# A change to a kernel

A Trainium2 kernel in raw Bass. Each change is traced through the code before it is run; then its result is given, and at the end why.

## The inputs

From the reference program:

~~~python
D_MODEL = 1024
BATCH = 1
SEQ = 256
DEPTH = 2
CONV_DIM = 512
CONV_WIDTH = 3
NSA_HEADS = 8
NSA_GROUPS = 2
HEADS_PER_GROUP = NSA_HEADS // NSA_GROUPS
HEAD_DIM = 64
ROT_DIM = HEAD_DIM // 4
ROPE_THETA = 500000.0
CMP_BLOCK = 32
CMP_STRIDE = 16
CMP_HIDDEN = 256
SLC_BLOCK = 64
N_SELECT = 16
WINDOW = 512
MEM_LEN = 256
MEM_HEADS = 4
MEM_HEAD_DIM = 128
D_FF = 2816
Q_BLOCK = 128
EPS = 1e-6
NEG = -1e30
BIG = 1e30
SPLIT_SIZES = (CONV_DIM, CONV_DIM, CONV_DIM, NSA_HEADS * HEAD_DIM, 6 * NSA_GROUPS * HEAD_DIM, 3 * NSA_HEADS, MEM_HEADS * MEM_HEAD_DIM, 3 * D_MODEL)
MIX_IN = 3 * CONV_DIM + NSA_HEADS * HEAD_DIM + 6 * NSA_GROUPS * HEAD_DIM + 3 * NSA_HEADS + MEM_HEADS * MEM_HEAD_DIM + 3 * D_MODEL
RMS_EPS = 1e-6
SSD_HEAD_DIM = 64
SSD_D_INNER = D_MODEL
SSD_HEADS = SSD_D_INNER // SSD_HEAD_DIM
SSD_GROUPS = 4
SSD_D_STATE = 128
SSD_CONV = 4
SSD_CHUNK = 256
SSD_CONV_DIM = SSD_D_INNER + 2 * SSD_GROUPS * SSD_D_STATE
DIL_HEAD_DIM = 64
DIL_HEADS_PER_GROUP = 8
def setup_inputs(seed=0):
    out = dict(first_inputs(seed))
    for name, value in second_inputs(seed + 1).items():
        if name != "x":
            out[name + "_2"] = value
    return out
def setup_inputs(seed=0):
    import zlib
    import numpy as np
    out = dict(_drawn_inputs(seed))
    spreads = {}
    factors = {'mem_norm': 6.194,
     'cmp_pos_k': 8.0,
     'cmp_k_b1': 31.362,
     'cmp_v_b1': 8.0,
     'even_conv_b_2': 8.0,
     'even_ssd_norm_w_2': 2.826,
     'even_q_norm_2': 8.0,
     'even_k_norm_2': 8.0,
     'odd_norm_w_2': 8.0,
     'odd_q_norm_2': 8.0,
     'odd_k_norm_2': 8.0}
    for name, (base, spread) in spreads.items():
        noise = np.random.default_rng([zlib.crc32(name.encode()), seed]).standard_normal(out[name].shape)
        drawn = base * np.exp(spread * noise) if base else spread * noise
        out[name] = jnp.asarray(drawn.astype(out[name].dtype))
    for name, factor in factors.items():
        out[name] = (out[name] * factor).astype(out[name].dtype)
    return out
~~~

## The kernel

This version passes the check below. Parts that the changes do not touch are left out, as marked.

~~~python
from contextlib import ExitStack
import concourse.bass as bass
import numpy as np
from concourse import mybir
F32 = mybir.dt.float32
F32R = mybir.dt.float32r
I32 = mybir.dt.int32
ALU = mybir.AluOpType
ACT = mybir.ActivationFunctionType
AX = mybir.AxisListType
P = 128
SEQ, NT = 256, 2
D, KD = 1024, 8
DEPTH = 2
FF = 2816
FT = FF // P
CONV, CF = 512, 4
HD = 64
NHEAD = 8
NCMP = SEQ // 16 - 1
ROT = 8
THETA = 500000.0
MAGIC = 1.5 * 2.0**23
SSD_H, DIL_H, MOBA_H = 16, 24, 16
EPS = 1e-6
NEG = -1e30
# ... lines 27 to 37 stand in the diff
AT_A = AT_C + C_CHUNKS
AT_B = AT_A + A_CHUNKS
AT_D = AT_B + B_CHUNKS
AT_GATE = AT_D + D_CHUNKS
AT_BRANCH = AT_GATE + GATE_CHUNKS
AT_OUT = AT_BRANCH + BRANCH_CHUNKS
AT_FFN2 = AT_OUT + OUT_CHUNKS
LAYER_CHUNKS = AT_FFN2 + FFN_CHUNKS
# ... lines 46 to 52 left out
AT_OO = AT_OA + ODD_A
CHUNKS = AT_OO + ODD_OUT
LAST_SLOT = (LAYER_CHUNKS - 1) % SLOTS
assert LAYER_CHUNKS % SLOTS == 0 and CHUNKS % SLOTS == 0
UNIT, HIGHS = CHUNK // 3, 6
AHEAD = 2
U_FFN1, U_A, U_B, U_GATE = (3 * at for at in (AT_FFN1, AT_A, AT_B, AT_GATE))
# ... lines 60 to 66 stand in the diff
LAYER_SPLIT = [*range(U_FFN1, U_FFN1 + N_FFN), *AB_UNITS, *GATE_UNITS, *BRANCH_UNITS, *range(U_FFN2, U_FFN2 + N_FFN)]
TAIL_SPLIT = [*range(U_EA, U_EA + N_EA), *range(U_EB, U_EB + N_EB), *range(U_OB, U_OB + N_OB),
              *range(U_OA, U_OA + N_OA)]
assert 3 * LAYER_CHUNKS % HIGHS == 0 and U_B % HIGHS == 0
PLACES = 4
def place(u):
    for kind, first, n in (("gate", U_GATE, N_GATE), ("branch", U_BRANCH, N_BRANCH)):
# ... lines 74 to 76 left out
def occupants(units, before):
    last = {place(u): n for n, u in zip(range(-HIGHS, 0), before)}
    free_at = []
    for n, u in enumerate(units):
        if place(u) not in last:
            last[place(u)] = units.index(u - place(u)[1]) - 1
        free_at.append(last[place(u)] + 1)
        last[place(u)] = n
    return free_at
LAYER_ROOM = occupants(LAYER_SPLIT, LAYER_SPLIT[-HIGHS:])
TAIL_ROOM = occupants(TAIL_SPLIT, LAYER_SPLIT[-HIGHS:])
BANKS = {"G": 2, "T": 2, "Y": 4}
# ... lines 89 to 95 stand in the diff
EVEN_UNITS = [("dil", h, 0) for h in range(8)]
ODD_UNITS = [("moba", h, 0) for h in range(MOBA_H)]
Y_STEPS = (7, 8, 10, 12)
LAG = {"mix": 2, "dil": 2, "moba": 2}
# ... lines 100 to 106 stand in the diff
        self.number = {}
    def add(self, ring, *name):
        self.number[name] = (ring, self.count[ring])
        self.count[ring] += 1
    def norm(self, name):
        for i in range(NT):
            for half in range(2):
# ... lines 114 to 117 left out
    def attention(self, tag, units):
        lag = LAG[tag]
        for s in range(len(units) + lag + 1):
            if s < len(units):
                for b in range(BRANCHES[units[s][0]]):
                    self.add("G", "S", tag, s, b)
            if tag == "mix":
                for n in gates_at(s):
                    self.add("G", "gate", *divmod(n, 3))
# ... lines 127 to 131 left out
    def ffn(self, f):
        self.norm(("ffn", f))
        for t in range(FT):
            self.add("G", "ff", f, t)
        self.four(("ffn_out", f))
def layer_jobs():
    j = Jobs()
    j.ffn(0)
    for h in range(4):
        j.add("G", "mk", h)
    j.norm("mix")
    for i in range(NT):
        j.add("Y", "mv", i)
    for kind, at in MIX_TILES:
        j.add("G", kind, at)
    for kind, at in ROPED:
        j.add("T", "rot", kind, at)
# ... lines 149 to 157 stand in the diff
        for b in range(3):
            j.add("G", "branch", m, b)
    j.four("mixed")
    j.ffn(1)
    assert all(j.count[r] % BANKS[r] == 0 for r in BANKS), j.count
    return j
def tail_jobs():
    j = Jobs()
    j.norm("even")
    for t in range(16):
        j.add("G", "xbc", t)
    for t in range(4):
        j.add("G", "eg", t)
# ... lines 171 to 179 left out
    for g in range(4):
        j.add("G", "cb", g)
# ... lines 182 to 184 left out
    for n in range(8):
        j.add("G", "decay", n)
# ... lines 187 to 190 left out
    j.norm("odd")
# ... lines 192 to 194 left out
    for t in range(8):
        j.add("G", "og", t)
# ... lines 197 to 201 left out
FRONT = Jobs()
FRONT.norm("mem")
LAYER, TAIL = layer_jobs(), tail_jobs()
CONST = {
    "ident": P, "inv": 1, "causal": 384, "dil0": 384, "dil1": 384, "dil2": 384, "reach": 384,
    "cmp_add": 2 * NCMP, "cmp_one": 2 * NCMP, "upto": P, "ones": P, "rotate": P,
# ... lines 208 to 214 stand in the diff
    "ge": KD, "go": KD, "gssd": KD, "cw": 64, "cb": 16, "dtb": SSD_H, "alog": SSD_H, "dskip": SSD_H,
    "qn_dil": HD, "kn_dil": HD, "qn_moba": HD, "kn_moba": HD,
}
def columns(table):
    at, found = 0, {}
    for name, n in table.items():
# ... lines 221 to 223 left out
def build(nc, weights, par, par2, const, posts, x_in, mem_in, pos_in, out):
    ctx = ExitStack()
    with ctx:
# ... lines 227 to 230 left out
        def bc(ap, axis, n):
            shape = list(ap.shape)
            shape.insert(axis, n)
            return ap.unsqueeze(axis).broadcast_to(shape)
        psum = ctx.enter_context(nc.psum_tensor("psum", [P, 8, 512], F32))
        FIRST_BANK = {"G": 0, "T": 2, "Y": 4}
        full = [sem(f"full{b}") for b in range(8)]
        free = [sem(f"free{b}") for b in range(8)]
        lay = [0]
        class Job:
            def __init__(self, *name, plus=0):
                part = FRONT if name in FRONT.number else LAYER if name in LAYER.number else TAIL
                ring, n = part.number[name]
                self.at = FIRST_BANK[ring] + n % BANKS[ring]
                self.bank = psum[:, self.at, :]
                before = 0
                if part is not FRONT:
                    before = lay[0] * (LAYER.count[ring] // BANKS[ring]) + FRONT.count[ring] // BANKS[ring]
                self.round = before + (n // BANKS[ring]) + plus
                self.full, self.free = full[self.at], free[self.at]
            def wait_empty(self, eng):
                eng.wait_ge(self.free, self.round + 1)
            def wait_full(self, eng):
                eng.wait_ge(self.full, self.round + 1)
            def wait_emptied(self, eng):
                eng.wait_ge(self.free, self.round + 2)
# ... lines 257 to 279 left out
        def high_part(eng, u, it=0):
            unit = Split(u, it)
            eng.wait_ge(w_full[unit.slot], unit.arrived)
            eng.wait_ge(h_room, unit.room)
            eng.activation(unit.high, unit.raw, ACT.Copy).then_inc(h_ready, 1)
# ... lines 285 to 307 left out
        def A(name):
            return pl[:, par_at[name][0]:par_at[name][1]]
        def A2(name):
            return p2[:, par2_at[name][0]:par2_at[name][1]]
        ident = C("ident")
# ... lines 313 to 344 left out
        sg = r1.take(KD * 3, SEQ)
# ... lines 346 to 354 left out
        hk, hv = r1.take(2, 2 * NCMP), r1.take(2, 2, 4, 32)
        kcT, vc = r1.take(2, NCMP), r1.take(2, HD)
        vtok, gate = r1.take(NT, 2 * P), r1.take(NT, 24)
# ... lines 358 to 366 left out
        usb, cu, cacc = s1.take(2, SEQ), s1.take(2, SEQ + 2), s1.take(2, SEQ)
# ... lines 368 to 370 left out
        flat = s2.take(2, 16, 2, NCMP)
# ... lines 372 to 409 left out
        w_used = [sem(f"w_used{s}") for s in range(SLOTS)]
# ... lines 411 to 495 left out
        def _(sp):
# ... lines 497 to 507 left out
            def round_of_slots(r):
                for s in range(SLOTS):
                    sp.wait_ge(w_used[s], r + (s == LAST_SLOT))
# ... lines 511 to 520 left out
        def _(pool):
# ... lines 522 to 529 left out
            def body():
                for j, slot in enumerate((0, 1, 0)):
# ... lines 532 to 535 left out
                    if j == 1:
                        pool.wait_ge(l_ready, Split(U_GATE).count - 1)
# ... lines 538 to 548 left out
        def _(pe):
            lay[0] = 0
            used = []
            def mm(bank, lhsT, rhs, start, stop, signal=None):
                ins = pe.matmul(bank, lhsT, rhs, start=start, stop=stop)
                if signal is not None:
                    ins.then_inc(signal, 1)
                elif used:
                    ins.then_inc(used.pop(0), 1)
            def turn(bank, tile, signal=None):
                ins = pe.transpose(bank, tile, ident)
                if signal is not None:
                    ins.then_inc(signal, 1)
                elif used:
                    ins.then_inc(used.pop(0), 1)
            def chunk(n, plus=0):
                pe.wait_ge(w_full[n % SLOTS], 16 * (chunk_round(n) + plus + 1))
                return ring[:, n % SLOTS, :]
# ... lines 567 to 599 left out
            def split_feature(job, u):
                job.wait_empty(pe)
                _, todo = split_tile(job, 0, u)
                for n, args in enumerate(todo):
                    products(*args, job.full if n == KD - 1 else None)
                used.append(h_room)
# ... lines 606 to 646 left out
            def attention(tag, units, q_of, k_of, v_of, extra=None):
# ... lines 648 to 661 left out
                def turns(s, branches):
                    pe.wait_ge(p_ready, base + s + 1)
                    for b in branches:
                        job = Job("PT", tag, s, b)
                        job.wait_empty(pe)
                        tiles = prob_tiles(units[s][0], s, b)
                        for n, tile in enumerate(tiles):
                            turn(job.bank[:, n * P:(n + 1) * P], tile, job.full if n == len(tiles) - 1 else None)
                def outputs(s):
# ... lines 671 to 675 left out
                    for b in range(BRANCHES[kind]):
# ... lines 677 to 682 left out
                        else:
                            v0, v1 = v_of(s, b)
                            todo.append((job.bank[half, 0:SEQ], v0, pt[:, 0:SEQ]))
                            todo.append((job.bank[half, P:SEQ], v1, pt[:, SEQ:3 * P]))
                    if kind == "nsa":
                        _, a, g = units[s]
                        rows = slice(32 * a, 32 * a + 32)
                        todo.append((job.bank[half, 0:SEQ], vc[rows, g, :], PcT[rows, g, :]))
                    for n, (o, v, p) in enumerate(todo):
                        mm(o, v, p, n == 0, n == len(todo) - 1, job.full if n == len(todo) - 1 else None)
# ... lines 693 to 703 left out
            def mixer(k):
                pe.wait_ge(hm_ready, lay[0] + 1)
                w = chunk(AT_C)
                for h in range(3):
                    feature_tile(Job("mk", h), w[:, h * MTILE:], hmT)
                used.append(w_used[AT_C % SLOTS])
                norm("mix", k)
                w = chunk(AT_C + 1)
                feature_tile(Job("mk", 3), w, hmT)
                jobs = [Job("mv", i) for i in range(NT)]
                for kk in range(KD):
                    if kk == 4:
                        used.append(w_used[(AT_C + 1) % SLOTS])
                        w = chunk(AT_C + 2)
                    at = (MTILE if kk < 4 else 0) + kk % 4 * 512
                    for i, job in enumerate(jobs):
                        if kk == 0:
                            job.wait_empty(pe)
# ... lines 722 to 727 stand in the diff
                parted(k - 1)
                turn_next = []
                def rotated():
                    if turn_next:
                        kind, at = turn_next.pop(0)
                        Job(kind, at).wait_emptied(pe)
                        job = Job("rot", kind, at)
                        job.wait_empty(pe)
                        pe.matmul(job.bank[:, 0:SEQ], C("rotate"), rope_in[:, ROPED.index((kind, at)), :],
# ... lines 737 to 743 stand in the diff
                        turn_next.append((kind, at))
                pe.wait_ge(l_ready, Split(U_B + N_B - 1).count)
                ws = [H_ring[:, 0:N_B * UNIT], ring_r[:, AT_B % SLOTS, :]]
                for i in range(NT):
                    job = Job("tok", i)
                    job.wait_empty(pe)
                    for kk in range(KD):
                        products(job.bank[:, 0:280], [h[:, i, kk, :] for h in (hH, hL)],
# ... lines 752 to 787 stand in the diff
                    job.wait_empty(pe)
                    for a in range(4):
                        at = a * 2 * NCMP
                        mm(job.bank[:, at:at + 2 * NCMP], rope_in[:, a, i * P:(i + 1) * P],
                           kcT.rearrange("p g n -> p (g n)"), True, True, job.full if a == 3 else None)
                def compressed_turned():
                    pe.wait_ge(cmp_p, lay[0] + 1)
                    job = Job("cmp_PT")
                    job.wait_empty(pe)
                    for g in range(2):
                        for i in range(NT):
                            turn(job.bank[:, g * SEQ + i * P:g * SEQ + (i + 1) * P],
                                 Pc[:, i, 4 * g:4 * g + 4, :].rearrange("p h n -> p (h n)"),
# ... lines 801 to 810 stand in the diff
                    kind, a, g = MIX_UNITS[s]
                    return qmT[:, a, :] if kind == "mem" else rope_out[g * HD:(g + 1) * HD, a, :]
                def k_of(s, b):
                    kind, a, g = MIX_UNITS[s]
                    return mkT[:, a, :] if kind == "mem" else rope_out[g * HD:(g + 1) * HD, 4 + b, :]
                def v_of(s, b):
                    kind, a, g = MIX_UNITS[s]
                    if kind == "mem":
                        return [mv[:, n, a * P:(a + 1) * P] for n in range(NT)]
                    at = b * P + g * HD
                    return [vtok[:, n, at:at + HD] for n in range(NT)]
                pe.wait_ge(rope_ready, (lay[0] + 1) * len(ROPED))
                all_emptied(pe, [(n, i) for n in ("tok", "mv") for i in range(NT)]
                            + [(n, h) for n in ("qm", "mk") for h in range(4)])
                attention("mix", MIX_UNITS, q_of, k_of, v_of, gates)
                for m in range(KD):
                    for b in range(3):
# ... lines 828 to 834 left out
                        for kk in range(4):
                            at = n % 2 * 512 + kk * P
                            products(job.bank[:, 0:SEQ], [w[:, at:at + P] for w in (unit.high, unit.low)],
                                     [y[:, 4 * b + kk, :] for y in (yH, yL)],
                                     kk == 0, kk == 3, job.full if kk == 3 else None)
                        if n % 2:
                            used.append(h_room)
                        if n % 6 == 5:
                            used.append(w_used[(AT_BRANCH + n // 6) % SLOTS])
                project("mixed", AT_OUT, KD, mergedT, lambda kk: pe.wait_ge(merged, KD * lay[0] + kk + 1))
            def project(name, at, k, lhs, before):
                jobs = [Job(name, j) for j in range(4)]
# ... lines 847 to 861 left out
            def token_blocks(name, blocks, at):
                for c in range(blocks):
                    jobs = [Job(name, c, i) for i in range(NT)]
# ... lines 865 to 1006 left out
        def _(act_):
            lay[0] = 0
            own = Own(act_, sem("act_own"), ACT_OWN)
# ... lines 1010 to 1069 left out
            def copy(job, dst, src, func=ACT.Copy, **kw):
                job.wait_full(act_)
                act_.activation(dst, src, func, **kw).then_inc(job.free, 1)
            def attention(tag, units, extra=None):
                base = unit_base(tag)
                def exps(s):
# ... lines 1076 to 1079 left out
                    for n, ((a, b), c) in enumerate(todo):
                        p = scores_of(kind, s)[:, a:b]
                        ins = act_.activation(p, p, ACT.Exp, bias=nmx[:, s % 2, c:c + 1],
                                              scale=scale, accum_out=sm[:, s % 2, c:c + 1])
                        if n == len(todo) - 1:
                            ins.then_inc(exp_done, 1)
# ... lines 1086 to 1103 left out
            def mixer(k):
                def memory_keys(h):
                    job = Job("mk", h)
                    copy(job, mkT[:, h, :], job.bank[:, 0:SEQ])
                memory_keys(0)
                norm(k, tiles=[0])
                memory_keys(1)
                norm(k, tiles=[1])
                memory_keys(2)
                norm_parts("mix")
                for u in AB_UNITS[:HIGHS]:
                    high_part(act_, u)
# ... lines 1116 to 1119 left out
                for i in range(NT):
                    job = Job("mv", i)
                    copy(job, mv[:, i, :], job.bank)
                for n, (kind, at) in enumerate(MIX_TILES):
                    if 1 <= n < len(AB_UNITS) - HIGHS + 1:
                        high_part(act_, AB_UNITS[n + HIGHS - 1])
                    job = Job(kind, at)
                    if kind == "u":
                        copy(job, usb[:, at % 2, :], job.bank[:, 0:SEQ])
                    elif (kind, at) in ROPED:
                        copy(job, rope_in[:, ROPED.index((kind, at)), :], job.bank[:, 0:SEQ])
                    elif kind == "qm":
                        copy(job, qmT[:, at, :], job.bank[:, 0:SEQ])
                for i in range(NT):
                    job = Job("tok", i)
# ... lines 1135 to 1168 stand in the diff
                    if s in Y_STEPS:
                        branch_high(Y_STEPS.index(s))
                    if s >= len(MIX_UNITS):
                        high_part(act_, BRANCH_UNITS[s - len(MIX_UNITS)])
                def branch_high(g):
                    a, b = Y_GROUPS[g]
                    if g == 0:
# ... lines 1176 to 1182 left out
                attention("mix", MIX_UNITS, gates)
                for n in range(2):
                    branch_high(4 + n)
                    high_part(act_, BRANCH_UNITS[2 + n])
                table(ACT.Sqrt)
                for u in BRANCH_UNITS[PLACES:]:
                    high_part(act_, u)
                act_.wait_ge(merged, KD * lay[0] + KD)
                split(U_FFN2, 0, AHEAD)
                for i in range(NT):
                    post("mixed", 1.0, [i])
                    norm(k + 1, tiles=[i])
# ... lines 1195 to 1294 left out
        def _(dve):
            lay[0] = 0
            own = Own(dve, sem("dve_own"), DVE_OWN)
# ... lines 1298 to 1303 left out
            def norm(name, k, gain, dst=None, scale=None):
                def turned(i, half):
# ... lines 1306 to 1311 left out
                    tiles = job.bank.rearrange("p (k t) -> p k t", k=4)
                    if gain is None:
                        ins = dve.tensor_copy(to, tiles)
                    else:
                        ins = dve.tensor_tensor(to, tiles, bc(gain[:, 4 * half:4 * half + 4], 2, P), ALU.mult)
                    ins.then_inc(job.free, 1)
# ... lines 1318 to 1331 left out
            def post(name, p, slot, loads, tiles=range(NT), root_of=None):
                dve.wait_ge(gp_full[slot], 16 * loads)
                for i in tiles:
# ... lines 1335 to 1337 left out
                    jobs = [Job(name, 2 * i + half) for half in range(2)]
                    for half, job in enumerate(jobs):
                        cols = slice(half * 512, (half + 1) * 512)
                        dve.scalar_tensor_tensor(xs[:, i, cols], job.bank, prstd[:, i:i + 1], gpost[:, slot, cols],
                                                 ALU.mult, ALU.mult).then_inc(job.free, 1)
# ... lines 1343 to 1348 left out
            def ffn(f, k, gain):
# ... lines 1350 to 1353 left out
                if f == 0:
                    dve.tensor_tensor(hmT, memT, bc(A("gmem"), 2, SEQ), ALU.mult).then_inc(hm_ready, 1)
                def gated(t, it=0):
# ... lines 1357 to 1364 left out
                    dve.tensor_tensor(gL[:, t % 2, :], g, gH[:, t % 2, :].bitcast(F32), ALU.subtract)\
                        .then_inc(job.free, 1)
# ... lines 1367 to 1374 left out
            def attention(tag, units, evacuate, extra=None):
                base = unit_base(tag)
                def front(s):
# ... lines 1378 to 1382 left out
                    for b in range(BRANCHES[kind]):
                        job = Job("S", tag, s, b)
                        job.wait_full(dve)
                        if kind == "mem":
                            own(dve.tensor_reduce(m[:, 0:2], job.bank.rearrange("p (i n) -> p i n", i=NT), AX.X, ALU.max))
                            dve.tensor_copy(S_[:, 0:512], job.bank).then_inc(job.free, 1)
# ... lines 1389 to 1395 left out
                        for i, ((o, n), c) in enumerate(zip(to, at)):
                            src = i * P
                            ins = dve.tensor_tensor_reduce(S_[:, o:o + n], job.bank[:, src:src + n], mask[:, src:src + n],
                                                           1.0, NEG, ALU.add, ALU.max, m[:, c:c + 1])
                            if i:
                                ins.then_inc(job.free, 1)
# ... lines 1402 to 1410 left out
                def back(s):
# ... lines 1412 to 1423 left out
                    for n, ((u, v), c) in enumerate(todo):
                        p = scores_of(kind, s)[:, u:v]
                        ins = dve.tensor_scalar(p, p, r[:, c:c + 1], None, ALU.mult)
                        if n == len(todo) - 1:
                            ins.then_inc(p_ready, 1)
# ... lines 1429 to 1442 left out
            def mixer(k, p):
# ... lines 1444 to 1452 left out
                def rotated():
# ... lines 1454 to 1461 left out
                    dve.tensor_tensor(rt[:, r % 2, 1, :], job.bank[:, 0:SEQ], sinT, ALU.mult).then_inc(job.free, 1)
# ... lines 1463 to 1466 left out
                for n, (kind, at) in enumerate(MIX_TILES):
# ... lines 1468 to 1470 left out
                    if kind == "cg":
                        c_, v_ = cu[:, at % 2, :], cacc[:, at % 2, :]
                        w = A("convw")[:, 3 * at:3 * at + 3]
                        Job("u", at).wait_emptied(dve)
                        job.wait_full(dve)
                        dve.tensor_tensor(c_[:, 2:2 + SEQ], job.bank[:, 0:SEQ], usb[:, at % 2, :], ALU.mult)\
                            .then_inc(job.free, 1)
# ... lines 1478 to 1480 left out
                            own.settle()
                            own(dve.scalar_tensor_tensor(v_, c_[:, t:t + SEQ], w[:, t:t + 1], v_, ALU.mult, ALU.add))
                    elif kind == "bg":
                        job.wait_full(dve)
                        own.settle()
                        dve.tensor_tensor(yconvT[:, at, :], job.bank[:, 0:SEQ], cacc[:, at % 2, :], ALU.mult)\
# ... lines 1487 to 1503 stand in the diff
                add = C("cmp_add").rearrange("p (i n) -> p i n", i=NT)
                one = C("cmp_one").rearrange("p (i n) -> p i n", i=NT)
                for i in range(NT):
                    job = Job("cmp_S", i)
                    job.wait_full(dve)
                    s4 = job.bank[:, 0:NHEAD * NCMP].rearrange("p (a g n) -> p g a n", a=4, g=2)
                    for g in range(2):
                        ins = dve.tensor_tensor(cs[:, i, 4 * g:4 * g + 4, :], s4[:, g], bc(add[:, i], 1, 4), ALU.add)
                        if g:
                            ins.then_inc(job.free, 1)
                        else:
                            own(ins)
                for i in range(NT):
                    Job("cmp_S", i).wait_emptied(dve)
# ... lines 1518 to 1520 left out
                dve.tensor_tensor(flat_cs, flat_cs, bc(cstat[:, 0, :], 2, NCMP), ALU.subtract).then_inc(cmp_sub, 1)
                dve.wait_ge(cmp_exp, lay[0] + 1)
                for i in range(NT):
                    own(dve.tensor_tensor(cs[:, i], cs[:, i], bc(one[:, i], 1, NHEAD), ALU.mult))
# ... lines 1525 to 1531 left out
                g0 = gate.rearrange("p i (h b) -> p i h b", b=3)[:, :, :, 0]
# ... lines 1533 to 1535 left out
                for i in range(NT):
                    ins = dve.tensor_tensor(Pc[:, i, :, 0:NCMP], cs[:, i], bc(c3[:, i], 2, NCMP), ALU.mult)
                    if i:
                        ins.then_inc(cmp_p, 1)
                    else:
                        own(ins)
                def evacuate(unit, job, rows):
                    kind, a, g = unit
                    y = ymemT if kind == "mem" else ynsaT
                    dve.tensor_copy(y[rows, a, :], job.bank[rows, 0:SEQ]).then_inc(job.free, 1)
# ... lines 1546 to 1556 left out
                for m in range(KD):
                    for b in range(3):
                        job = Job("branch", m, b)
                        job.wait_full(dve)
                        Job("gate", m, b).wait_emptied(dve)
                        dst = mergedT[:, m, :] if b == 0 else mt[:, b - 1, :]
                        dve.tensor_tensor(dst, job.bank[:, 0:SEQ], sg[:, 3 * m + b, :], ALU.mult).then_inc(job.free, 1)
                        job.wait_emptied(dve)
                        if b:
                            ins = dve.tensor_tensor(mergedT[:, m, :], mergedT[:, m, :], mt[:, b - 1, :], ALU.add)
                            if b == 2:
                                ins.then_inc(merged, 1)
# ... lines 1569 to 1576 left out
            for b in range(8):
                dve.memset(small[:, 56 + b:57 + b], 0.0).then_inc(free[b], 1)
# ... lines 1579 to 1624 left out
            for t in range(16):
# ... lines 1626 to 1631 left out
                for j in (1, 2, 3):
                    own.settle()
                    ins = dve.scalar_tensor_tensor(v_, c_[:, j:j + SEQ], w[:, j:j + 1], v_, ALU.mult, ALU.add)
                    if j == 3:
                        ins.then_inc(conv_done, 1)
                    else:
                        own(ins)
            def heads_normed(n, heads, copied, gains, pieces):
# ... lines 1640 to 1655 left out
                dve.tensor_scalar(v, sums, 1.0 / HD, EPS, ALU.mult, ALU.add).then_inc(qk_var, 1)
# ... lines 1657 to 1718 left out
            dve.tensor_tensor(dt3[:, 7], dt3[:, 6], bc(neg_a, 1, NT), ALU.mult).then_inc(a_ready, 1)
            all_emptied(dve, [("xs", n) for n in range(4)])
            for i in range(NT):
                ins = dve.tensor_tensor(xs[:, i, :].rearrange("p (h d) -> p h d", h=SSD_H),
                                        xtok[:, i, :].rearrange("p (h d) -> p h d", h=SSD_H),
                                        bc(dt3[:, 6, i], 2, HD), ALU.mult)
                if i:
                    ins.then_inc(xdt_ready, 1)
            for g in range(4):
                job = Job("cb", g)
                job.wait_full(dve)
                dve.tensor_tensor(cbm[:, g, :], job.bank[:, 0:384], C("reach"), ALU.mult).then_inc(job.free, 1)
            Job("acs").wait_emptied(dve)
            acs = dts[:, 2, :]
            for n in range(9):
                if n >= 1:
                    dve.wait_ge(decay_exp, n)
                    e = ebuf[:, (n - 1) % 2]
                    dve.tensor_tensor(e, e, bc(cbm[:, (n - 1) // 2, :], 1, 2), ALU.mult).then_inc(decay_done, 1)
                if n < 8:
                    job = Job("decay", n)
                    job.wait_full(dve)
                    for hh in range(2):
                        h = 2 * n + hh
                        for i in range(NT):
                            e = ebuf[:, n % 2, hh, 0:SEQ] if i == 0 else ebuf[:, n % 2, hh, SEQ:384]
                            ins = dve.tensor_scalar(e, job.bank[:, hh * SEQ + i * P:(hh + 1) * SEQ],
                                                    acs[:, i * SSD_H + h:i * SSD_H + h + 1], 0.0,
                                                    ALU.subtract, ALU.min)
                            if hh and i:
                                ins.then_inc(job.free, 1)
# ... lines 1750 to 1753 left out
            def even_out(unit, job, rows):
                _, h, _ = unit
                dve.tensor_tensor(mixedT[rows, 8 + h // 2, :], job.bank[rows, 0:SEQ], egT[rows, h // 2, :],
                                  ALU.mult).then_inc(job.free, 1)
# ... lines 1758 to 1762 left out
            for i in range(NT):
                for half in range(2):
# ... lines 1765 to 1767 left out
                    dve.tensor_tensor(ysb[:, i, cols], job.bank, yt[:, i, cols], ALU.add).then_inc(job.free, 1)
                    job.wait_emptied(dve)
            y8 = ysb.rearrange("p i (g d) -> p (i g) d", g=4)
            def y_steps(s):
# ... lines 1772 to 1783 left out
                elif s == 10:
                    own.settle()
                    dve.tensor_tensor(y8, y8, bc(stat[:, 2, 0:8], 2, 256), ALU.mult).then_inc(y_ready, 1)
            attention("dil", EVEN_UNITS, even_out, y_steps)
            for n in range(4):
# ... lines 1789 to 1791 left out
                dve.tensor_tensor(mixedT[:, 4 * half:4 * half + 4, i * P:(i + 1) * P],
                                  job.bank.rearrange("p (k t) -> p k t", k=4),
                                  bc(A2("gssd")[:, 4 * half:4 * half + 4], 2, P), ALU.mult).then_inc(job.free, 1)
            def residual(name, banks=range(4)):
                for j in banks:
# ... lines 1797 to 1799 left out
                    dve.tensor_tensor(to, to, job.bank, ALU.add).then_inc(job.free, 1)
# ... lines 1801 to 1812 left out
            def odd_out(unit, job, rows):
                _, h, _ = unit
                dve.tensor_tensor(mixedT[rows, h // 2, :], job.bank[rows, 0:SEQ], ogT[rows, h // 2, :],
                                  ALU.mult).then_inc(job.free, 1)
            attention("moba", ODD_UNITS, odd_out)
            residual("odd_out")
def constants():
# ... lines 1820 to 1845 left out
    angle = (token[:, None].astype(np.float32) * freq.astype(np.float32)).astype(np.float64)
    for name, f in (("cos2", np.cos), ("sin2", np.sin)):
        c[name] = f(angle).reshape(NT, P, ROT).transpose(1, 0, 2).reshape(P, -1)
    assert all(c[k].shape == (P, CONST[k]) for k in CONST)
    return np.concatenate([c[k] for k in CONST], 1).astype(np.float32)
def by_partition(v):
    return v.reshape(-1, P).T
def mtile(w, a, n=P):
    k = w.shape[0] // P
    return w[:, a:a + n].reshape(k, P, n).transpose(1, 0, 2).reshape(P, k * n)
def packed(rows):
    out = np.zeros((len(rows), P, CHUNK), np.float32)
    for c, pieces in enumerate(rows):
        at = 0
# ... lines 1860 to 1863 left out
def groups(pieces, n):
    return [pieces[i:i + n] for i in range(0, len(pieces), n)]
def layer_chunks(v, l):
    def ffn(w_in, w_out):
        a, b = ([mtile(w_in, z + t * P) for t in range(FT)] for z in (0, FF))
        o = [w_out[t * P:(t + 1) * P] for t in range(FT)]
        tiles = [a[0], b[0], a[1], b[1], o[0]]
        for t in range(2, FT):
            tiles += [a[t], b[t], o[t - 1]]
        return groups(tiles + [o[-1]], 3)
    w = v["w_mix_in"][l]
    q0, kv0 = 3 * CONV, 3 * CONV + 512
    g0 = kv0 + 768
    qm0, mg0 = g0 + 24, g0 + 24 + 512
    def pick(columns):
# ... lines 1879 to 1895 stand in the diff
        t = mtile(v[name][l], 0, 256)
        rows += [[t[:, :2048]], [t[:, 2048:]]]
    rows += [[mtile(w, mg0 + b * D + t * P) for b in range(3)] for t in range(KD)]
    nsa = v["w_branch_nsa"][l].reshape(2, 4, HD, D).transpose(1, 0, 2, 3).reshape(512, D)
    branch = (v["w_branch_conv"][l], nsa, v["w_branch_mem"][l])
    rows += [[mtile(w_, t * P) for t in pair for w_ in branch] for pair in groups(list(range(KD)), 2)]
    rows += groups([v["w_mix_out"][l][k * P:(k + 1) * P] for k in range(KD)], 3)
    rows = ffn(v["ffn1_w_in"][l], v["ffn1_w_out"][l]) + rows + ffn(v["ffn2_w_in"][l], v["ffn2_w_out"][l])
    assert len(rows) == LAYER_CHUNKS
    return packed(rows)
def tail_chunks(v):
# ... lines 1907 to 1909 left out
    rows = groups([mtile(w, xbc0 + t * P) for t in range(16)] + [mtile(w, g0 + t * P) for t in range(4)], 3)
    def blocks(w_, starts):
        return [w_[k * P:(k + 1) * P, a:a + 512] for a in starts for k in range(KD)]
    starts = [b + c * 512 for b in (q0, k0, v0) for c in range(3)] + [0, 512]
    last = groups(blocks(w, starts), 6)
    last[-1] = last[-1] + [mtile(w, dt0, SSD_H)]
    rows += last
    rows += groups([v["even_w_out_2"][0][k * P:(k + 1) * P] for k in range(12)], 3)
    rows += groups(blocks(o, [c * 512 for c in range(6)]), 6)
    rows += groups([mtile(o, 3 * D + t * P) for t in range(8)], 3)
    rows += groups([v["odd_w_out_2"][0][k * P:(k + 1) * P] for k in range(8)], 3)
    assert len(rows) == CHUNKS - DEPTH * LAYER_CHUNKS
# ... lines 1922 to 1928 stand in the diff
        "convw": v["conv_w"][l].reshape(3, CF, P).transpose(2, 1, 0).reshape(P, -1),
        "posk": positions(v["cmp_pos_k"][l]), "posv": positions(v["cmp_pos_v"][l]),
        "b1k": by_partition(v["cmp_k_b1"][l]), "b1v": by_partition(v["cmp_v_b1"][l]),
        "w2k": mtile(v["cmp_k_w2"][l], 0, HD), "w2v": mtile(v["cmp_v_w2"][l], 0, HD),
    }
    assert all(p[k].shape == (P, PARAM[k]) for k in PARAM)
    return np.concatenate([p[k] for k in PARAM], 1)
def tail_parameters(v):
    def everywhere(a):
        return np.broadcast_to(a, (P, a.size))
    p = {
        "ge": by_partition(v["even_norm_w_2"][0]), "go": by_partition(v["odd_norm_w_2"][0]),
        "gssd": by_partition(v["even_ssd_norm_w_2"][0]),
        "cw": v["even_conv_w_2"][0].reshape(16, P, 4).transpose(1, 0, 2).reshape(P, 64),
# ... lines 1943 to 1949 left out
    return np.concatenate([p[k] for k in PARAM2], 1)
def kernel(**inputs):
    import concourse.bacc as bacc
    from concourse.bass_utils import run_bass_kernel_spmd
    v = {k: np.asarray(a) for k, a in inputs.items()}
    def tiles(a):
        return np.ascontiguousarray(a[0].reshape(NT, P, D).transpose(1, 0, 2))
    arrays = {
        "weights": np.concatenate([layer_chunks(v, l) for l in range(DEPTH)] + [tail_chunks(v)]),
        "par": np.concatenate([layer_parameters(v, l) for l in range(DEPTH)], 1),
        "par2": tail_parameters(v),
        "const": constants(),
        "posts": np.stack([v[n][l] for l in range(DEPTH) for n in ("ffn1_norm_post", "mix_norm_post", "ffn2_norm_post")]),
        "x": tiles(v["x"]), "mem": tiles(v["mem"]), "positions": v["positions"],
    }
    arrays = {k: np.ascontiguousarray(a) for k, a in arrays.items()}
    nc = bacc.Bacc("TRN2", target_bir_lowering=False, num_devices=1)
    ins = {
# ... lines 1968 to 1976 left out
~~~

## The check

Each version is built for the chip and then run in the instruction-level simulator with its race detector on. The run must end, and the outputs must be finite and agree with the reference within bounds. A version can fail by a data race, a semaphore race, a deadlock, NaN or inf, wrong values, a read of memory that it has not written, or a refusal by the build. The simulator fills memory that was never written with NaN and refuses most reads of bytes that still belong to an earlier tile. The race detector takes semaphore waits and drains, with what follows from them, as order. Queue order serves between TensorE's matmuls and transposes, except in the row-tile case below; on another engine it does not order a compute instruction's write after an earlier compute instruction's read, whatever the distance. It also counts as data races, when nothing orders them, two engines on one PSUM bank and 32-partition quadrant, reads included; two matmuls from different row tiles of one tiling mode into one bank and quadrant; and two Pool instructions in which different Q7 cores both read or both write the same 16 partitions, the cores being counted from each operand's start partition. A wait on an engine's compute instruction covers its earlier compute instructions. Most reads of SBUF or PSUM bytes last written under another tensor's name are refused, padding included.

## Change 1, to the kernel above

~~~diff
--- before.py
+++ after.py
@@ -27,11 +27,11 @@
 SCALE = HD**-0.5
 SCALE_MEM = 128**-0.5
 CHUNK, SLOTS = 3072, 4
-ACT_OWN, DVE_OWN = 22, 105
+ACT_OWN, DVE_OWN = 26, 119
 TWO_PI = (6.28125, 0.0019350051879882812, 3.0199159795e-07)
 PI_BELOW = 3.1415925
 MTILE = KD * P
-FFN_CHUNKS, A_CHUNKS, B_CHUNKS, C_CHUNKS, D_CHUNKS = FT, 9, 1, 3, 4
+FFN_CHUNKS, A_CHUNKS, B_CHUNKS, C_CHUNKS, D_CHUNKS = FT, 8, 1, 4, 4
 GATE_CHUNKS, BRANCH_CHUNKS, OUT_CHUNKS = 8, 4, 3
 AT_FFN1 = 0
 AT_C = FFN_CHUNKS
@@ -60,7 +60,8 @@
 U_BRANCH, U_FFN2 = 3 * AT_BRANCH, 3 * AT_FFN2
 U_EA, U_EB, U_OB, U_OA = (3 * at for at in (AT_EA, AT_EB, AT_OB, AT_OA))
 N_BRANCH = 12
-N_FFN, N_A, N_B, N_GATE, N_EA, N_EB, N_OB, N_OA = 3 * FT, 26, 3, 24, 20, 45, 24, 8
+N_FFN, N_A, N_B, N_GATE, N_EA, N_EB, N_OB, N_OA = 3 * FT, 24, 3, 24, 20, 45, 24, 8
+EARLY_GATES = 2
 AB_UNITS = [*range(U_A, U_A + N_A), *range(U_B, U_B + N_B)]
 GATE_UNITS = [*range(U_GATE, U_GATE + N_GATE)]
 BRANCH_UNITS = [*range(U_BRANCH, U_BRANCH + N_BRANCH)]
@@ -89,7 +90,7 @@
 MIX_TILES = (
     [n for f in range(CF) for n in (("u", f), ("cg", f), ("bg", f))]
     + [("q", a) for a in range(4)] + [("kslc", 0), ("kwin", 0)]
-    + [("kc", 0), ("kc", 1), ("vc", 0), ("vc", 1)] + [("qm", h) for h in range(4)]
+    + [("kc", 0), ("vc", 0)] + [("qm", h) for h in range(4)]
 )
 ROPED = [("q", a) for a in range(4)] + [("kslc", 0), ("kwin", 0)]
 MIX_UNITS = [("mem", h, 0) for h in range(4)] + [("nsa", u // 2, u % 2) for u in range(8)]
@@ -100,7 +101,7 @@
 SCORE_BUFFERS = 3
 BRANCHES = {"nsa": 2, "mem": 1, "dil": 3, "moba": 1}
 def gates_at(s):
-    return range(2 * s, 2 * s + 2) if s < len(MIX_UNITS) else ()
+    return range(min(2 * s + EARLY_GATES, N_GATE), min(2 * s + 2 + EARLY_GATES, N_GATE))
 class Jobs:
     def __init__(self):
         self.count = dict.fromkeys(BANKS, 0)
@@ -149,9 +150,10 @@
     for i in range(NT):
         j.add("Y", "tok", i)
     for c in range(2):
-        for m in range(2):
-            j.add("G", "hid", c, m)
-    for name in (("cmp_kv",), ("cmp_S", 0), ("cmp_S", 1), ("cmp_PT",)):
+        j.add("G", "hid", c)
+    for n in range(EARLY_GATES):
+        j.add("G", "gate", *divmod(n, 3))
+    for name in (("hidT", 0), ("hidT", 1), ("cmp_kv",), ("cmp_S", 0), ("cmp_S", 1), ("cmp_PT",)):
         j.add("T", *name)
     j.attention("mix", MIX_UNITS)
     for m in range(KD):
@@ -208,7 +210,7 @@
     "cos2": 2 * ROT, "sin2": 2 * ROT,
 }
 PARAM = {
-    "g1": KD, "gm": KD, "g2": KD, "gmem": KD, "convw": CF * 3, "posk": 16, "posv": 16,
+    "g1": KD, "gm": KD, "g2": KD, "gmem": KD, "convw": CF * 3, "posk": 32, "posv": 32,
     "b1k": 2, "b1v": 2, "w2k": 2 * HD, "w2v": 2 * HD,
 }
 PARAM2 = {
@@ -722,6 +724,8 @@
                         mm(job.bank, hmT[:, kk, i * P:(i + 1) * P], w[:, at:at + 512],
                            kk == 0, kk == KD - 1, job.full if kk == KD - 1 else None)
                 used.append(w_used[(AT_C + 2) % SLOTS])
+                chunk(AT_A - 1)
+                used.append(w_used[(AT_A - 1) % SLOTS])
                 normed("mix")
                 pe.wait_ge(const_in, 16)
                 pe.wait_ge(par_in, 16)
@@ -737,7 +741,7 @@
                                   start=True, stop=True).then_inc(job.full, 1)
                 for n, (kind, at) in enumerate(MIX_TILES):
                     split_feature(Job(kind, at), U_A + n)
-                    if n % 3 == 2 or n == len(MIX_TILES) - 1:
+                    if n % 3 == 2:
                         used.append(w_used[(AT_A + n // 3) % SLOTS])
                     rotated()
                     if (kind, at) in ROPED:
@@ -752,36 +756,46 @@
                                  [w[:, kk * 280:(kk + 1) * 280] for w in ws],
                                  kk == 0, kk == KD - 1, job.full if kk == KD - 1 else None)
                 used.extend([h_room] * N_B + [w_used[AT_B % SLOTS]])
+                def gate_tile(n):
+                    m, b = divmod(n, 3)
+                    split_feature(Job("gate", m, b), U_GATE + n)
+                    if b == 2:
+                        used.append(w_used[(AT_GATE + m) % SLOTS])
+                def hidden_turned(c):
+                    Job("hid", c).wait_emptied(pe)
+                    job = Job("hidT", c)
+                    job.wait_empty(pe)
+                    for m in range(2):
+                        pe.transpose(job.bank[:, m * 2 * NCMP:(m + 1) * 2 * NCMP],
+                                     usb[0:2 * NCMP, c, m * P:(m + 1) * P], ident[0:2 * NCMP, 0:2 * NCMP])\
+                            .then_inc(job.full, m)
                 for c in range(2):
-                    for g in range(2):
-                        Job("kc" if c == 0 else "vc", g).wait_emptied(pe)
-                    jobs = [Job("hid", c, m) for m in range(2)]
+                    Job("kc" if c == 0 else "vc", 0).wait_emptied(pe)
+                    job = Job("hid", c)
+                    job.wait_empty(pe)
                     for jj in range(16):
                         if jj % 8 == 0:
                             w = chunk(AT_D + 2 * c + jj // 8)
-                        for m, job in enumerate(jobs):
-                            if jj == 0:
-                                job.wait_empty(pe)
-                            at = jj % 8 * 256 + m * P
-                            mm(job.bank[:, 0:2 * NCMP], w[:, at:at + P],
-                               flat[:, c, jj, :, :].rearrange("p g n -> p (g n)"),
-                               jj == 0, jj == 15, job.full if jj == 15 else None)
+                        mm(job.bank[0:2 * NCMP, 0:256], flat[:, c, jj, :, :].rearrange("p g n -> p (g n)"),
+                           w[:, jj % 8 * 256:(jj % 8 + 1) * 256], jj == 0, jj == 15, job.full if jj == 15 else None)
                         if jj % 8 == 7:
                             used.append(w_used[(AT_D + 2 * c + jj // 8) % SLOTS])
+                hidden_turned(0)
+                gate_tile(0)
+                hidden_turned(1)
                 job = Job("cmp_kv")
                 job.wait_empty(pe)
-                for m in range(2):
-                    Job("hid", 0, m).wait_emptied(pe)
+                Job("hidT", 0).wait_emptied(pe)
                 for g in range(2):
                     for m in range(2):
                         mm(job.bank[g * HD:(g + 1) * HD, 0:NCMP], A("w2k")[:, m * HD:(m + 1) * HD],
                            hk[:, m, g * NCMP:(g + 1) * NCMP], m == 0, m == 1)
-                for m in range(2):
-                    Job("hid", 1, m).wait_emptied(pe)
+                Job("hidT", 1).wait_emptied(pe)
                 for g in range(2):
                     for m in range(2):
                         mm(job.bank[:, (g + 1) * HD:(g + 2) * HD], hv[:, m, g].rearrange("p j n -> p (j n)"),
                            A("w2v")[:, m * HD:(m + 1) * HD], m == 0, m == 1, job.full if g and m else None)
+                gate_tile(1)
                 job.wait_emptied(pe)
                 for i in range(NT):
                     job = Job("cmp_S", i)
@@ -801,10 +815,7 @@
                                  job.full if g and i else None)
                 def gates(s):
                     for n in gates_at(s):
-                        m, b = divmod(n, 3)
-                        split_feature(Job("gate", m, b), U_GATE + n)
-                        if b == 2:
-                            used.append(w_used[(AT_GATE + m) % SLOTS])
+                        gate_tile(n)
                     if s == 1:
                         compressed_turned()
                 def q_of(s, b):
@@ -1135,34 +1146,53 @@
                     job.wait_full(act_)
                     own(act_.activation(vtok[:, i, :], job.bank[:, 0:2 * P], ACT.Copy))
                     copy(job, gate[:, i, :], job.bank[:, 2 * P:2 * P + 24], ACT.Sigmoid)
+                Job("cg", CF - 1).wait_emptied(act_)
+                for c in range(2):
+                    job = Job("hid", c)
+                    copy(job, usb[0:2 * NCMP, c, :], job.bank[0:2 * NCMP, 0:256])
+                    if c == 0:
+                        for u in GATE_UNITS[:3]:
+                            high_part(act_, u)
+                job = Job("hidT", 0)
+                job.wait_full(act_)
                 for m in range(2):
-                    job = Job("hid", 0, m)
-                    copy(job, hk[:, m, :], job.bank[:, 0:2 * NCMP], ACT.Gelu_apprx_tanh, bias=A("b1k")[:, m:m + 1])
-                for u in GATE_UNITS[:3]:
-                    high_part(act_, u)
+                    ins = act_.activation(hk[:, m, :], job.bank[:, m * 2 * NCMP:(m + 1) * 2 * NCMP],
+                                          ACT.Gelu_apprx_tanh, bias=A("b1k")[:, m:m + 1])
+                    if m:
+                        ins.then_inc(job.free, 1)
+                    else:
+                        own(ins)
+                job = Job("hidT", 1)
+                job.wait_full(act_)
                 for m in range(2):
-                    job = Job("hid", 1, m)
-                    job.wait_full(act_)
                     for g in range(2):
-                        ins = act_.activation(hv[:, m, g, :, 0:NCMP],
-                                              bc(job.bank[:, g * NCMP:(g + 1) * NCMP], 1, 4),
+                        at = (2 * m + g) * NCMP
+                        ins = act_.activation(hv[:, m, g, :, 0:NCMP], bc(job.bank[:, at:at + NCMP], 1, 4),
                                               ACT.Gelu_apprx_tanh, bias=A("b1v")[:, m:m + 1])
-                        if g == 1:
+                        if m and g:
                             ins.then_inc(job.free, 1)
+                        else:
+                            own(ins)
                 job = Job("cmp_kv")
                 job.wait_full(act_)
                 for g in range(2):
                     rows = slice(g * HD, (g + 1) * HD)
                     own(act_.activation(kcT[rows, g, :], job.bank[rows, 0:NCMP], ACT.Copy))
                 copy(job, vc, job.bank[:, HD:3 * HD].rearrange("p (g d) -> p g d", g=2))
+                def gate_copy(n):
+                    job = Job("gate", *divmod(n, 3))
+                    copy(job, sg[:, n, :], job.bank[:, 0:SEQ], ACT.Sigmoid)
+                for n in range(EARLY_GATES):
+                    gate_copy(n)
                 act_.wait_ge(cmp_sub, lay[0] + 1)
                 act_.activation(cs, cs, ACT.Exp, scale=SCALE).then_inc(cmp_exp, 1)
+                for n in range(EARLY_GATES):
+                    high_part(act_, GATE_UNITS[n + 3])
                 def gates(s):
                     for n in gates_at(s):
                         if n + 3 < N_GATE:
                             high_part(act_, GATE_UNITS[n + 3])
-                        job = Job("gate", *divmod(n, 3))
-                        copy(job, sg[:, n, :], job.bank[:, 0:SEQ], ACT.Sigmoid)
+                        gate_copy(n)
                     if s == 1:
                         job = Job("cmp_PT")
                         copy(job, PcT, job.bank.rearrange("p (g t) -> p g t", g=2))
@@ -1487,17 +1517,22 @@
                             .then_inc(job.free, 1)
                     elif kind in ("kc", "vc"):
                         c = 0 if kind == "kc" else 1
-                        pos = A("posk" if c == 0 else "posv")
+                        pos = A("posk" if c == 0 else "posv").rearrange("p (two j) -> p two j", two=2)
                         job.wait_full(dve)
-                        for odd in range(2):
-                            rows = slice(odd * HD, (odd + 1) * HD)
-                            tokens = job.bank[rows, 0:SEQ].rearrange("p (n j two) -> p two j n", j=8, two=2)[:, odd]
-                            for jh in range(2):
-                                ins = dve.tensor_tensor(flat[rows, c, 8 * jh:8 * jh + 8, at, :],
-                                                        tokens[:, :, jh:jh + NCMP],
-                                                        bc(pos[rows, 8 * jh:8 * jh + 8], 2, NCMP), ALU.add)
-                                if odd and jh:
-                                    ins.then_inc(job.free, 1)
+                        for g in range(2):
+                            own_rows = slice(g * HD, (g + 1) * HD)
+                            for odd in range(2):
+                                rows = slice(odd * HD, (odd + 1) * HD)
+                                tokens = job.bank[own_rows, 0:SEQ]\
+                                    .rearrange("p (n j two) -> p two j n", j=8, two=2)[:, odd]
+                                for jh in range(2):
+                                    ins = dve.tensor_tensor(flat[rows, c, 8 * jh:8 * jh + 8, g, :],
+                                                            tokens[:, :, jh:jh + NCMP],
+                                                            bc(pos[own_rows, odd, 8 * jh:8 * jh + 8], 2, NCMP), ALU.add)
+                                    if g and odd and jh:
+                                        ins.then_inc(job.free, 1)
+                                    else:
+                                        own(ins)
                     rotated()
                     if (kind, at) in ROPED:
                         pending.append((kind, at))
@@ -1879,17 +1914,14 @@
         return mtile(w[:, columns], 0)
     def head_pair(a):
         return pick(np.r_[q0 + a * HD:q0 + (a + 1) * HD, q0 + (4 + a) * HD:q0 + (5 + a) * HD])
-    def twice(c, g):
-        at = kv0 + c * P + g * HD
-        return pick(np.r_[at:at + HD, at:at + HD])
     tiles = [mtile(w, o * CONV + f * P) for f in range(CF) for o in (0, 2, 1)]
     tiles += [head_pair(a) for a in range(4)] + [mtile(w, kv0 + 2 * P), mtile(w, kv0 + 4 * P)]
-    tiles += [twice(c, g) for c in range(2) for g in range(2)] + [mtile(w, qm0 + h * P) for h in range(4)]
+    tiles += [mtile(w, kv0 + c * P) for c in range(2)] + [mtile(w, qm0 + h * P) for h in range(4)]
     m = v["w_mem_kv"][l]
     mk = [mtile(m, h * P) for h in range(4)]
     mv = mtile(m, 512, 512)
     rows = [mk[:3], [mk[3], mv[:, :2048]], [mv[:, 2048:]]]
-    rows += groups(tiles, 3)
+    rows += [[]] + groups(tiles, 3)
     columns_b = np.r_[kv0 + 3 * P:kv0 + 4 * P, kv0 + 5 * P:kv0 + 6 * P, g0:g0 + 24]
     rows += [[mtile(w[:, columns_b], 0, 280)]]
     for name in ("cmp_k_w1", "cmp_v_w1"):
@@ -1922,7 +1954,7 @@
     return packed(rows)
 def layer_parameters(v, l):
     def positions(p):
-        return p.reshape(16, 2, HD).transpose(1, 2, 0).reshape(P, 16)
+        return np.tile(p.reshape(16, 2, HD).transpose(2, 1, 0).reshape(HD, 32), (2, 1))
     p = {
         "g1": by_partition(v["ffn1_norm_pre"][l]), "gm": by_partition(v["mix_norm_pre"][l]),
         "g2": by_partition(v["ffn2_norm_pre"][l]), "gmem": by_partition(v["mem_norm"][l]),
~~~

### Trace

1. Hunks, in order.
 - ACT_OWN 22→26, DVE_OWN 105→119. A_CHUNKS 9→8, C_CHUNKS 3→4. N_A 26→24, EARLY_GATES = 2.
 - MIX_TILES: two kc/vc tiles in place of four. gates_at is shifted by two.
 - Jobs: ring G gets `hid` c (2, was 4), then gates 0 and 1. Ring T gets `hidT` 0 and 1.
 - PARAM: posk and posv grow from 16 to 32 columns.
 - PE: an empty chunk AT_A-1 is waited for and released. The hidden product has its operands swapped, output [30, 256]. Transposes are added, and gate_tile is called early.
 - Act: hid is copied into `usb`, Gelu reads hidT, and two gate copies and two high parts come early.
 - DVE: kc/vc moves rows between partition halves.
 - Host: tiles, an empty row, and the positions layout.

2. Chunk arithmetic. AT_C = 22, AT_A = 26 (was 25), AT_B = 34, AT_D = 35, AT_GATE = 39. A layer still has 22+4+8+1+4+8+4+3+22 = 76 chunks, and 76 % 4 = 0. U_B = 102 and 102 % 6 = 0, so the assertion holds. U_A = 78, which is 0 modulo 6 and follows 66 FFN units, also 0 modulo 6. AB_UNITS is now the continuous run 78..104, with B in places 0, 1, 2, which matches `H_ring[:, 0:N_B * UNIT]`.

3. Does every A chunk get released? MIX_TILES has 12+4+2+2+4 = 24 entries. `if n % 3 == 2` fires at n = 2, 5, ..., 23: eight releases for eight chunks. Host `tiles` has the same 24 in the same order, and `[[]] + groups(tiles, 3)` gives the empty row and eight full ones. The dropped last-tile clause is not needed, since 23 % 3 = 2.

4. The empty chunk 25 sits in slot 1. `chunk(AT_A - 1)` waits for its arrival, and the appended w_used[1] is popped by a later unsignalled matmul. Two names now queue there (slots 0 and 1), and one is popped per matmul. Could Act stall on chunk 27, needed by AB unit 83 before the mv copies? Its slot 3 is freed by chunk 23, popped at kk == 4 in mv. That PE loop needs hmT and chunk 24, not the later Act work. It is reached.

5. Act's loop over tiles takes high parts for 1 ≤ n < 27-6+1 = 22. n = 1 gives AB unit 6, n = 11 gives 16, n = 21 gives 26, the last. All 27 are covered within 24 tiles.

6. Ring order. In G the declared order is hid 0, hid 1, gate 0, gate 1, then attention. PE runs hid 0, hid 1, gate_tile(0), gate_tile(1). In T it is hidT 0, hidT 1, cmp_kv, cmp_S 0, cmp_S 1, cmp_PT, and PE follows that order. G changes by -2 (kc/vc) and -2 (hid), T by +2, so the parity in the closing assertion survives.

7. gates_at: s = 0 gives 2, 3; s = 5 gives 12, 13; s = 10 gives 22, 23; s = 11 and above gives an empty range by the min. With 0 and 1 early, each of 24 gates occurs once. High parts: units 0-2, then 3 and 4, then n+3 from n = 2, that is 5 onward, up to 23. No gap.

8. DVE kc/vc. Input `job.bank[own_rows]` starts at partition 64g and output `flat[rows...]` at 64·odd. Is a shift between input and output allowed? The Trainium skill's VectorE page models an output start quadrant separately from input ones, and its hang rule concerns two SBUF inputs; here one input is PSUM, and `pos[own_rows, ...]` starts where it does. Shapes are [64, 8, 15] throughout. The host gives [HD, 2, 16] flattened and tiled twice, so column odd·16+j holds position 2j+odd, which the device view `p (two j)` reads. Four (g, odd) blocks times two jh fill all of flat.

9. Own counts. DVE: 8 instructions per tile, 7 with own, two tiles: 14 = 119-105. Act: one for hk, three for hv: 4 = 26-22. They agree.

10. Hidden product. lhsT is flat [128, 30], rhs is w [128, 256], output partitions 0-29. Weight columns `jj % 8 * 256` match the [k, 256] layout. The accumulation runs from jj == 0 to 15 in one bank with no other group between.

11. `usb` as a landing place. Could Act overwrite a `usb` row that DVE still reads? `Job("cg", CF - 1).wait_emptied(act_)` waits for the last DVE read, which covers earlier ones. PE reads `usb[0:30, c, ...]` after `Job("hid", c).wait_emptied(pe)`, so those bytes are written under that name. The next layer's write to usb follows Act's wait for hidT full. Other tenants of arena s1 are in left-out lines, and nothing printed places one over usb in this interval.

12. Transposes: in [30, 128], identity [30, 30], out [128, 30] at columns 0 and 30. Both are on row tile 0, and disjoint columns need no accumulation; the skill's PSUM page says clearing bits leaves data. `.then_inc(job.full, m)` adds 0, then 1. Does full rise twice? No: the total is 1 per round, raised by the second transpose, and matmul-class instructions complete in program order by the skill's TensorE page. Whether an increment of 0 is accepted, the skill does not say; it is the odd form here.

13. Act reads hidT: hk takes columns m·30..m·30+30, hv takes (2m+g)·15..+15, both written. `job.free` rises once, on the last instruction of each. cmp_kv waits hidT 0 before hk and hidT 1 before hv. These replace the removed waits on hid.

14. Deadlock question around early gates. GATE units 0-2 sit in chunk 39, slot 3, free once chunk 35 is released after jj = 7 of c = 0 and popped at jj = 8. Act waits there between hid 0 and hid 1, while PE can finish hid 1 in the other bank. B's three h_room entries are popped by the unsignalled hid matmuls. gate_tile(0) uses hid 0's bank, already emptied by Act; gate_tile(1) uses hid 1's. Act's gate_copy(1) precedes its wait on cmp_sub, and PE issues gate_tile(1) before cmp_S, so the chain runs forward. Act's high part of GATE unit 4 needs the h_room of gate_tile(0), popped by the first cmp_kv matmul since the raw transposes do not pop. It comes. The low parts are in left-out lines, so their engine order stays unverified.

15. `sg` columns 0 and 1 are written earlier than before. The previous layer's readers finished before `merged`, on which Act waited. DVE's later read uses `Job("gate", m, b).wait_emptied(dve)`, still one copy per job.

16. Weighing: indices, rounds, own counts and releases all agree. The riskiest new access is PE's read of usb in hidden_turned, closed by `Job("hid", c).wait_emptied(pe)`, with the cg wait guarding Act's write. Remaining doubts are the increment of 0 and the unseen order of the low parts. The forecast is a pass.

Verdict before the run: it passes the check (chance of passing: 73 in 100).

### Result

The version was refused by the build.

~~~text
AssertionError: I-2039 :  PE Matmult out=[dt.float32@psum_set+1024:[[4096, 128], [1, 30]]] in=[dt.float32@cst_set:[[2525, 30], [1, 30]], dt.float32@Sb_set:[[2304, 30], [1, 128]]] start_tensor_calc=True stop_tensor_calc=True is_transpose=True tile_size=(32, 128) tile_position=(0, 0)  update:S[full2]+=0 changes semaphore full2 (id: 102) by zero: no wait can observe that update
~~~

## Trying a fix

Step 12 found the form: `.then_inc(job.full, m)` in `hidden_turned` adds 0 at m = 0. The message's `update:S[full2]+=0` is that first transpose into the T bank. The repair must signal only the second; no other printed increment has a variable amount.

~~~diff
--- before.py
+++ after.py
@@ -767,7 +767,8 @@
                     job.wait_empty(pe)
                     for m in range(2):
-                        pe.transpose(job.bank[:, m * 2 * NCMP:(m + 1) * 2 * NCMP],
-                                     usb[0:2 * NCMP, c, m * P:(m + 1) * P], ident[0:2 * NCMP, 0:2 * NCMP])\
-                            .then_inc(job.full, m)
+                        ins = pe.transpose(job.bank[:, m * 2 * NCMP:(m + 1) * 2 * NCMP],
+                                           usb[0:2 * NCMP, c, m * P:(m + 1) * P], ident[0:2 * NCMP, 0:2 * NCMP])
+                        if m:
+                            ins.then_inc(job.full, 1)
                 for c in range(2):
                     Job("kc" if c == 0 else "vc", 0).wait_emptied(pe)
~~~

The first transpose now carries no update, and the second raises `job.full` by 1, so each `hidT` job still adds one per round and a wait on it covers the earlier transpose. No entry of `used` moves and no own count changes. A fault behind the refusal could still show: the left-out low parts of the early gates, or the arena around `usb`. The printed order supports a pass. Chance of passing: 77 in 100.

The patched version passed the check.

The pass confirms that the zero update was the only obstacle that this check finds; the patched version was not run on a chip. The patch cures the fault: the second transpose alone signals, as callers of `turn` already arrange, so no order is added or lost and the change stays whole. The forecast's doubts about the low parts and `usb` rested partly on left-out lines; the run showed no fault there.

## Why change 1 failed

The message states the deciding rule: a semaphore update of zero is rejected, because no wait can observe it.

Before the change, the hidden matmuls passed `job.full if jj == 15 else None` to `mm`, which attaches either an increment of 1 or none on that semaphore. The raw transposes went round that guard.

The trace in hindsight. Step 12 reached the exact line and computed "adds 0, then 1", then left open whether such an increment is accepted. Step 16 listed "the increment of 0" as a remaining doubt and still forecast a pass. An open question was counted as a small doubt, though this was the only update of its form among the printed lines.

The printed code pointed the other way. Both helpers, `mm` and `turn`, guard with `if signal is not None`, and callers write `job.full if n == len(tiles) - 1 else None`. An instruction that should not raise `job.full` gets no `then_inc` on it. Step 12 should have weighed a refusal of the zero update as the likeliest failure.

Step 14 is right that the raw transposes do not pop `used`, and the patched version keeps it so. The recounts of steps 2, 3, 5, 7 and 9 hold: 76 chunks, eight releases, 27 units, 24 gates, own counts +14 and +4. The trace named no second fault, and the run of the patched version showed none.

To carry over. Where a loop index or other computed value is passed as a semaphore increment, evaluate it for every value that it takes, the first one included: the check refuses an update of zero, so an instruction that must not signal should carry no increment at all.
